# A change to a kernel

A Trainium2 kernel in Tile. Each change is traced through the code before it is run; then its result is given, and at the end why.

## The inputs

From the reference program:

~~~python
D_MODEL = 1024
BATCH = 1
SEQ = 512
DEPTH = 1
ML_HEADS = 4
ML_WIDTH = D_MODEL
ML_HEAD_DIM = ML_WIDTH // ML_HEADS
ML_CHUNK = 64
CONV_WIDTH = 4
FOX_HEADS = 8
FOX_WIDTH = D_MODEL
FOX_HEAD_DIM = FOX_WIDTH // FOX_HEADS
Q_BLOCK = 128
POOL_GROUPS = 4
POOL_WIDTH = D_MODEL
POOL_GROUP_DIM = POOL_WIDTH // POOL_GROUPS
POOL_WINDOWS = (2, 4, 8, 16)
N_BRANCH = 3
EPS = 1e-6
SPLIT_SIZES = ((ML_WIDTH,) * 5 + (ML_HEADS,) * 2 + (FOX_WIDTH,) * 4 + (FOX_HEADS,)
               + (POOL_WIDTH,) * 2 + (N_BRANCH * D_MODEL,))
N_IN = sum(SPLIT_SIZES)
SPLIT_POINTS = tuple(np.cumsum(SPLIT_SIZES)[:-1].tolist())
kernel_name = "hybrid_mlstm_fox_pool_gated"
_first_inputs = setup_inputs
_narrow_inputs = setup_inputs
~~~

The reference program's inputs, by name, type and shape:

~~~text
x: float32 [1, 512, 1024]
norm_g: float32 [1, 1024]
w_in: float32 [1, 1024, 14352]
conv_w: float32 [1, 4, 2048]
ml_bi: float32 [1, 4]
ml_bf: float32 [1, 4]
ml_norm_g: float32 [1, 1024]
fox_bf: float32 [1, 8]
pool_w: float32 [1, 4, 256, 256]
pool_scale: float32 [1, 1024]
w_branch: float32 [1, 3, 1024, 1024]
w_out: float32 [1, 1024, 1024]
final_g: float32 [1024]
~~~

## The kernel

This version passes the check below. Parts that the changes do not touch are left out, as marked.

~~~python
import contextlib
import concourse.bass as bass
import concourse.tile as tile
from concourse import mybir
from concourse.masks import make_identity
F32 = mybir.dt.float32
F32R = mybir.dt.float32r
AF = mybir.ActivationFunctionType
ALU = mybir.AluOpType
AX = mybir.AxisListType
P = 128
S = 512
D = 1024
KT = D // P
NT = S // P
AH = 4
BH = 8
WINDOWS = (2, 4, 8, 16)
# ... lines 19 to 37 stand in the diff
        if g % 2 == 0:
            u += [("pw", g // 2)]
        if g == 0:
            for d in range(KT):
                u += [("g", 0, d), ("wb", 0, d)]
    for hp in range(BH // 2):
        for h in (2 * hp, 2 * hp + 1):
            if h % 2:
                u += [("bv", hp, 0), ("bv", hp, 1)]
            u += [("bq", h), ("bk", h), ("bz", h)]
        if hp == 0:
            for d in range(KT):
                u += [("g", 2, d), ("wb", 2, d)]
    u += [("g", 1, d) for d in range(KT)] + [("wb", 1, d) for d in range(KT)]
    for e in range(2):
        for kp in range(4):
            u += [("wo", e, kp)]
    return u
VG = 2 * P + 16
K0 = (0, 3, 6, 8)
def width(u):
    return (K0[u[1] + 1] - K0[u[1]]) * VG if u[0] == "av0" else D
class Units:
    def __init__(self, nc, pool, w, order):
        self.nc, self.pool, self.w, self.order = nc, pool, w, order
# ... lines 63 to 76 stand in the diff
        self.load(i + 1)
        raw = self.loaded[i]
# ... lines 79 to 87 stand in the diff
        assert self.order[i] == what, (i, self.order[i], what)
        assert i < len(self.ready), what
        self.taken += 1
        return self.ready[i]
    def done(self, n):
# ... lines 93 to 99 stand in the diff
        wp = ctx.enter_context(tc.tile_pool(name="wp", bufs=4))
        wk = ctx.enter_context(tc.tile_pool(name="wk", bufs=11))
        st = ctx.enter_context(tc.tile_pool(name="st", bufs=1))
        sm = ctx.enter_context(tc.tile_pool(name="sm", bufs=4))
        ps = ctx.enter_context(tc.tile_pool(name="ps", bufs=5, space=bass.MemoryType.PSUM))
        dr = ctx.enter_context(tc.tile_pool(name="dr", bufs=1, space=bass.MemoryType.DRAM))
        ctx.enter_context(tc.manual_schedule())
        units = Units(nc, wp, w, plan())
        def work(name, shape=(P, S), dt=F32):
            return wk.tile(list(shape), dt, tag="work", name=name)
        def big(name, shape=(P, D), dt=F32):
            return st.tile(list(shape), dt, tag="big", name=name, bufs=10)
        def mx(name):
            return ps.tile([P, S], F32, tag="mx", name=name, bufs=5)
        def pj(name):
            return ps.tile([P, S], F32, tag="pj", name=name, bufs=3)
        def split(hi, lo, full):
            nc.scalar.copy(out=hi, in_=full)
            nc.vector.tensor_tensor(out=lo, in0=full, in1=hi.bitcast(F32), op=ALU.subtract)
        def mm3(out_, a, b, start, stop):
            ah, al = a
            bh, bl = b
            nc.tensor.matmul(out_, lhsT=ah, rhs=bh, start=start, stop=False)
            nc.tensor.matmul(out_, lhsT=ah, rhs=bl, start=False, stop=False)
# ... lines 124 to 138 stand in the diff
        def rows_rstd(ss, n, name):
            r = sm.tile([P, 1], F32, tag="rstd", name=f"r_{name}")
            nc.scalar.activation(out=r, in_=ss, func=AF.Sqrt, bias=epsc, scale=1.0 / n)
# ... lines 142 to 247 stand in the diff
            vf = st.tile([P, 2 * P], F32, tag="vf", name=f"{what}f{i}", bufs=1)
            uv = []
            def mm(pr):
                if pr == 0:
                    for half in range(2):
                        uv.append([t_.rearrange("p (k c) -> p k c", c=2 * P)
                                   for t_ in units.take(what, i, half)])
                o = pj(f"{what}{i}_{pr}")
                for j in range(2):
                    sl = slice((2 * pr + j) * P, (2 * pr + j + 1) * P)
                    for k in range(KT):
                        wh, wl = uv[k // 4]
                        mm3(o[:, j * 256:(j + 1) * 256], (hT[0][:, k, sl], hT[1][:, k, sl]),
                            (wh[:, k % 4], wl[:, k % 4]), k == 0, k == KT - 1)
                return o
            def evac(pr, o):
                o2 = o.rearrange("p (t c) -> p t c", c=2 * P)
                split(vhi[:, 2 * pr:2 * pr + 2], vlo[:, 2 * pr:2 * pr + 2], o2)
                if pr:
                    nc.scalar.copy(out=vf, in_=o2[:, 1])
# ... lines 268 to 273 stand in the diff
        def gates1():
# ... lines 275 to 283 stand in the diff
            nc.scalar.activation(out=u_, in_=z, func=AF.Abs)
            nc.scalar.activation(out=u_, in_=u_, func=AF.Exp, scale=-1.0)
        def gates2():
            z, lp, u_, w_, r_ = [gr[k] for k in ("z", "lp", "u", "w", "r")]
            nc.vector.tensor_scalar(out=w_, in0=u_, scalar1=1.0, scalar2=None, op0=ALU.add)
            nc.scalar.activation(out=lp, in_=w_, func=AF.Ln)
            nc.vector.scalar_tensor_tensor(out=r_, in0=w_, scalar=-1.0, in1=u_, op0=ALU.add,
                                           op1=ALU.subtract)
            nc.scalar.activation(out=u_, in_=lp, func=AF.Exp, scale=-1.0)
        def gates3():
            n = 72
            z, lp, u_, w_, r_ = [gr[k] for k in ("z", "lp", "u", "w", "r")]
            nc.vector.tensor_tensor(out=r_, in0=r_, in1=u_, op=ALU.mult)
            nc.vector.tensor_tensor(out=r_, in0=lp, in1=r_, op=ALU.subtract)
            lf = w_
# ... lines 299 to 320 stand in the diff
            gr["a4"] = a4
        def gates4():
            tp = mx("tp_a")
            for t in range(NT):
                nc.tensor.transpose(tp[:, t * AH:(t + 1) * AH], gr["a4"][:, t * P:(t + 1) * P],
                                    ident[:AH, :AH])
            nc.vector.tensor_copy(out=aT, in_=tp[:, :NT * AH])
        def ys_tile(name):
            y = big(name, (P, 2, S), F32R)
            return y[:, 0], y[:, 1]
        PM = (slice(0, 512), slice(512, 896), slice(896, 1152))
        def pm_tiles(name):
            hi = st.tile([P, 1152], F32R, tag="pmh", name=f"{name}h", bufs=1)
            lo = st.tile([P, 1152], F32R, tag="pml", name=f"{name}l", bufs=1)
            return ([hi[:, s_] for s_ in PM], [lo[:, s_] for s_ in PM],
                    st.tile([P, P], F32, tag="pmf", name=f"{name}f", bufs=1))
        ysA, ysB, ysC = [], [], []
        def mlstm_head(h):
# ... lines 339 to 341 left out
            def bcast():
                env["nmb"] = nmb = work(f"nmb{h}")
                env["exb"] = exb = sm.tile([P, S], F32, tag="exb", name=f"exb{h}", bufs=1)
                nc.gpsimd.dma_start(out=nmb, in_=rows[h:h + 1, :].partition_broadcast(P))
                nc.gpsimd.dma_start(out=exb, in_=rows[4 + h:5 + h, :].partition_broadcast(P))
            def emat():
                nmb = env["nmb"]
                nmm = work(f"nmm{h}")
                nc.gpsimd.affine_select(out=nmm, in_=nmb, pattern=[[0, NT], [1, P]],
                                        compare_op=ALU.is_ge, fill=NEG, base=0, channel_multiplier=-1)
                e = st.tile([P, 1280], F32, tag="emat", name=f"e{h}", bufs=1)
                env["e"] = [e[:, s_] for s_ in PM] + [e[:, 1152:]]
                for sb in range(NT):
                    s0 = sb * P
                    ac = aT[:, sb * AH + h:sb * AH + h + 1]
                    es = env["e"][sb]
                    if sb < NT - 1:
                        nc.scalar.activation(out=es[:, P:], in_=nmb[:, s0 + P:], func=AF.Exp, bias=ac)
                    nc.scalar.activation(out=es[:, :P], in_=nmm[:, s0:s0 + P], func=AF.Exp, bias=ac)
# ... lines 361 to 367 stand in the diff
                                            scalar2=None, op0=ALU.mult)
                    for j in range(1, 4):
                        nc.vector.scalar_tensor_tensor(
                            out=acc[:, j:], in0=u_[:, :S - j], scalar=col(C_CONV, ci * 4 + 3 - j),
                            in1=acc[:, j:], op0=ALU.mult, op1=ALU.add)
                    accs[nm, c] = acc
                at(0, rest)
                if nm == "ak" and c == 1:
                    at(0, silus)
            def silus():
                for nm in ("aq", "ak"):
                    hi = st.tile([P, 2, S], F32R, tag=f"{nm}h", name=f"{nm}h{h}", bufs=1)
                    lo = st.tile([P, 2, S], F32R, tag=f"{nm}l", name=f"{nm}l{h}", bufs=1)
                    fl = st.tile([P, 2, P], F32, tag=f"{nm}f", name=f"{nm}f{h}", bufs=1)
                    qk[nm] = (hi, lo, fl)
                    for c in range(2):
                        acc = accs[nm, c]
                        nc.scalar.activation(out=acc, in_=acc, func=AF.Silu)
                        split(hi[:, c], lo[:, c], acc)
                        nc.gpsimd.tensor_copy(out=fl[:, c], in_=acc[:, S - P:])
            def scores():
                (qh, ql, qf), (kh, kl, kf) = qk["aq"], qk["ak"]
                os_ = []
                for sb in range(NT):
                    s0 = sb * P
                    o = mx(f"sA{h}_{sb}")
                    if sb < NT - 1:
                        for c in range(2):
                            mm3(o[:, s0:], (kh[:, c, s0:s0 + P], kl[:, c, s0:s0 + P]),
# ... lines 397 to 401 left out
                    os_.append(o)
                env["pm"] = ph, pl, pf = pm_tiles(f"pA{h}")
                for sb in range(NT):
                    e = env["e"][sb]
                    nc.vector.scalar_tensor_tensor(out=pf if sb == NT - 1 else e, in0=os_[sb][:, sb * P:],
                                                   scalar=1.0 / 16.0, in1=e, op0=ALU.mult, op1=ALU.mult)
                for sb in range(NT - 1):
                    split(ph[sb], pl[sb], env["e"][sb])
            def values():
                vhi, vlo, vf = env["v"]
                ph, pl, pf = env["pm"]
                den = mx(f"den{h}")
                for sb in range(NT):
# ... lines 415 to 418 left out
                    else:
                        nc.tensor.matmul(den[:, s0:], lhsT=ones, rhs=pf, start=False, stop=True)
                nums = []
                for c in range(2):
                    num = mx(f"num{h}{c}")
                    cl = slice(c * P, (c + 1) * P)
                    for sb in range(NT):
                        s0 = sb * P
                        if sb < NT - 1:
                            mm3(num[:, s0:], (vhi[:, sb, cl], vlo[:, sb, cl]), (ph[sb], pl[sb]),
                                sb == 0, False)
                        else:
                            nc.tensor.matmul(num[:, s0:], lhsT=vf[:, cl], rhs=pf, start=False, stop=True)
                    nums.append(num)
                dn = work(f"dn{h}")
                nc.scalar.activation(out=dn, in_=den, func=AF.Abs)
                nc.vector.tensor_tensor(out=dn, in0=dn, in1=env["exb"], op=ALU.max)
                nc.vector.reciprocal(out=dn, in_=dn)
                env["hs"] = hs = [work(f"h{h}{c}") for c in range(2)]
                for c in range(2):
                    nc.vector.tensor_tensor(out=hs[c], in0=nums[c], in1=dn, op=ALU.mult)
            def squares():
                hs = env["hs"]
                sq = [work(f"sq{h}{c}") for c in range(2)]
                for c in range(2):
                    nc.scalar.activation(out=sq[c], in_=hs[c], func=AF.Square)
                nc.gpsimd.tensor_tensor(out=sq[0], in0=sq[0], in1=sq[1], op=ALU.add)
                s2 = [work(f"s2{h}{i}", dt=F32R) for i in range(2)]
                split(s2[0], s2[1], sq[0])
                env["s2"] = s2
            def norms():
                sso = mx(f"ss{h}")
                nc.tensor.matmul(sso, lhsT=onesr, rhs=env["s2"][0], start=True, stop=False)
                nc.tensor.matmul(sso, lhsT=onesr, rhs=env["s2"][1], start=False, stop=True)
                rr = work(f"rr{h}")
                nc.scalar.activation(out=rr, in_=sso, func=AF.Sqrt, bias=epsc, scale=1.0 / 256.0)
                nc.vector.reciprocal(out=rr, in_=rr)
                env["rr"] = rr
            def outs():
                for c in range(2):
                    hh = env["hs"][c]
                    nc.vector.tensor_tensor(out=hh, in0=hh, in1=env["rr"], op=ALU.mult)
                    nc.vector.tensor_tensor(out=hh, in0=hh, in1=env["g"][:, c], op=ALU.mult)
# ... lines 462 to 496 stand in the diff
                at(2, squares)
# ... lines 498 to 506 stand in the diff
            wdw = WINDOWS[g]
            tg = "aq" if g % 2 == 0 else "ak"
            env = {}
            def cu(c, o):
                if c == 0:
                    env["dh"] = st.tile([P, 2, S], F32R, tag=f"{tg}h", name=f"dh{g}", bufs=1)
                    env["dl"] = st.tile([P, 2, S], F32R, tag=f"{tg}l", name=f"dl{g}", bufs=1)
                u_, a, b = [work(f"pb{g}{c}{i}", (P, S + PAD)) for i in range(3)]
                nc.gpsimd.memset(u_[:, :PAD], 0.0)
                nc.scalar.copy(out=u_[:, PAD:], in_=o)
                def rest():
                    cur, first, k = u_, 0, 1
                    while k < wdw:
                        nxt = a if cur is not a else b
                        first += k
                        nc.vector.tensor_tensor(out=nxt[:, first:], in0=cur[:, first:],
                                                in1=cur[:, first - k:S + PAD - k], op=ALU.add)
                        cur = nxt
                        k *= 2
                    pre = C_PRE + 15 * g
                    nc.vector.tensor_tensor(out=cur[:, PAD:PAD + wdw - 1], in0=cur[:, PAD:PAD + wdw - 1],
                                            in1=cs[:, pre:pre + wdw - 1], op=ALU.mult)
                    nc.vector.scalar_tensor_tensor(out=cur[:, PAD:], in0=cur[:, PAD:], scalar=1.0 / wdw,
                                                   in1=u_[:, PAD:], op0=ALU.mult, op1=ALU.subtract)
                    split(env["dh"][:, c], env["dl"][:, c], cur[:, PAD:])
                at(0, rest)
            def cz(c, o):
                env["z", c] = z = work(f"cz{g}{c}")
                nc.scalar.activation(out=z, in_=o, func=AF.Silu)
            for c in range(2):
                unit(("cu", 2 * g + c), lambda o, c=c: cu(c, o))
            unit(("cz", 2 * g), lambda o: cz(0, o))
            def mm():
                o = proj("cz", 2 * g + 1)
                if g % 2 == 0:
                    pw[:] = [t_.rearrange("p (g k c) -> p g k c", g=2, k=2)
                             for t_ in units.take("pw", g // 2)]
                env["py"] = []
                for c in range(2):
                    p_ = mx(f"py{g}{c}")
                    cl = slice(c * P, (c + 1) * P)
                    for k in range(2):
                        mm3(p_, (pw[0][:, g % 2, k, cl], pw[1][:, g % 2, k, cl]),
                            (env["dh"][:, k], env["dl"][:, k]), k == 0, k == 1)
                    env["py"].append(p_)
                return o
            def evac(o):
                cz(1, o)
                def rest():
                    for c in range(2):
                        z = env["z", c]
                        nc.vector.scalar_tensor_tensor(out=z, in0=env["py"][c],
                                                       scalar=col(C_PS, 2 * g + c), in1=z,
                                                       op0=ALU.mult, op1=ALU.mult)
                        yh, yl = ys_tile(f"yC{g}{c}")
                        split(yh, yl, z)
                        ysC.append((yh, yl))
                at(0, rest)
            step(mm, evac, 1 if g % 2 == 0 else 2)
        vB = [None]
        def fox_head(h):
            cl = slice((h % 2) * P, (h % 2 + 1) * P)
            tg = "aq" if h % 2 == 0 else "ak"
            env = {}
            def qk_out(c, o):
                if c == 0:
                    env["h"] = st.tile([P, 2, S], F32R, tag=f"{tg}h", name=f"qkh{h}", bufs=1)
                    env["l"] = st.tile([P, 2, S], F32R, tag=f"{tg}l", name=f"qkl{h}", bufs=1)
                    env["f"] = st.tile([P, 2, P], F32, tag=f"{tg}f", name=f"qkf{h}", bufs=1)
                    env["nf"] = sm.tile([P, S], F32, tag="exb", name=f"nfb{h}", bufs=1)
                    nc.gpsimd.dma_start(out=env["nf"], in_=rows[8 + h:9 + h, :].partition_broadcast(P))
                split(env["h"][:, c], env["l"][:, c], o)
                nc.scalar.copy(out=env["f"][:, c], in_=o[:, :P])
            def scores():
                qh, kh = env["h"][:, 0], env["h"][:, 1]
                ql, kl = env["l"][:, 0], env["l"][:, 1]
                os_ = []
                for i in range(NT):
                    n, q0 = (i + 1) * P, i * P
# ... lines 586 to 594 left out
                for i in range(NT):
                    n, q0 = (i + 1) * P, i * P
# ... lines 597 to 614 left out
            def turn():
                env["pm"] = ph, pl, pf = pm_tiles(f"pB{h}")
                for kb in range(NT):
                    q0 = kb * P
                    tp = mx(f"tpB{h}{kb}")
# ... lines 620 to 625 left out
            def values():
                vhi, vlo, vf = vB[0]
                ph, pl, pf = env["pm"]
                o = mx(f"oB{h}")
                for kb in range(NT):
                    q0 = kb * P
# ... lines 632 to 652 left out
        def g_step(n, d):
            def evac(o):
# ... lines 655 to 657 left out
        def wb_step(n, d, ys, first, last):
            def mm():
                hi, lo = [t_.rearrange("p (k c) -> p k c", c=P) for t_ in units.take("wb", n, d)]
                o = pj(f"yb{n}{d}")
                for k in range(KT):
                    mm3(o, (hi[:, k], lo[:, k]), ys[k], k == 0, k == KT - 1)
                return o
            def evac(o):
                g_ = gate[n, d]
                if first:
                    merged[d] = st.tile([P, S], F32, tag="mg", name=f"mg{d}", bufs=8)
# ... lines 669 to 702 left out
        def out_mm(o, t, k, u):
            wh, wl = [u_[:, (k % 2) * S:(k % 2 + 1) * S] for u_ in u]
            tl = slice(t * P, (t + 1) * P)
            mm3(o, (mh[:, k, tl], ml[:, k, tl]), (wh, wl), k == 0, k == KT - 1)
        def half(e, t, o):
            rt = res[t][:, e * S:(e + 1) * S]
            nc.vector.tensor_tensor(out=rt, in0=o, in1=rt, op=ALU.add)
            ss = sm.tile([P, 1], F32, tag="fss", name=f"fss{e}{t}", bufs=8)
            junk = work(f"fsq{e}{t}")
            nc.scalar.activation(out=junk, in_=rt, func=AF.Square, accum_out=ss)
            return rt, ss
        os_ = [mx(f"out0{t}") for t in range(NT)]
        for kp in range(4):
            def mm(kp=kp):
                u = units.take("wo", 0, kp)
                for t in range(NT):
                    for k in (2 * kp, 2 * kp + 1):
                        out_mm(os_[t], t, k, u)
            step(mm)
        for t in range(NT):
            rt, ss = half(0, t, os_[t])
            ss0.append(ss)
            nc.gpsimd.tensor_tensor(out=rt, in0=rt, in1=fgb[:, :S], op=ALU.mult)
        us = [units.take("wo", 1, kp) for kp in range(4)]
        for t in range(NT):
            o = mx(f"out1{t}")
            for k in range(KT):
                out_mm(o, t, k, us[k // 2])
            rt, ss = half(1, t, o)
            sst = sm.tile([P, 1], F32, tag="ss", name=f"fst{t}")
            nc.vector.tensor_tensor(out=sst, in0=ss0[t], in1=ss, op=ALU.add)
            r = rows_rstd(sst, D, f"f{t}")
            nc.vector.scalar_tensor_tensor(out=rt, in0=rt, scalar=r, in1=fgb[:, S:], op0=ALU.mult,
                                           op1=ALU.mult)
            nc.scalar.activation(out=res[t][:, :S], in_=res[t][:, :S], func=AF.Copy, scale=r)
            nc.sync.dma_start(out=out[t * P:(t + 1) * P, S:], in_=rt)
            nc.sync.dma_start(out=out[t * P:(t + 1) * P, :S], in_=res[t][:, :S])
SPLIT = (D,) * 5 + (AH,) * 2 + (D,) * 4 + (BH,) + (D,) * 2 + (3 * D,)
NAMES = ("aq", "ak", "av", "ao", "az", "ai", "af", "bq", "bk", "bv", "bz", "bf", "cu", "cz", "g")
def pack(np, w_in, pool_w, w_branch, w_out):
# ... lines 743 to 746 left out
    units = []
    for u in plan():
        kind = u[0]
        if kind in ("av", "bv"):
            c0 = off[kind] + u[1] * 256
            b = w_in[u[2] * 512:(u[2] + 1) * 512, c0:c0 + 256].reshape(4, P, 256)
        elif kind == "av0":
            k0, k1 = K0[u[1]], K0[u[1] + 1]
            r = slice(k0 * P, k1 * P)
            parts = [w_in[r, off["av"]:off["av"] + 2 * P], w_in[r, off["ai"]:off["ai"] + 2 * AH],
                     w_in[r, off["bf"]:off["bf"] + BH]]
            b = np.concatenate(parts, axis=1).reshape(k1 - k0, P, VG)
        elif kind == "pw":
            b = pool_w[2 * u[1]:2 * u[1] + 2].reshape(4, P, 256)
        elif kind == "wb":
            b = w_branch[u[1]][:, u[2] * P:(u[2] + 1) * P].reshape(KT, P, P)
        elif kind == "wo":
            b = w_out[u[2] * 256:(u[2] + 1) * 256, u[1] * S:(u[1] + 1) * S].reshape(2, P, S)
        else:
            c0 = off[kind] + (u[1] * D + u[2] * P if kind == "g" else u[1] * P)
            b = w_in[:, c0:c0 + P].reshape(KT, P, P)
        units.append(b.transpose(1, 0, 2).reshape(P, -1))
    w = np.zeros((len(units), P, D), np.float32)
    for i, b in enumerate(units):
        w[i, :, :b.shape[1]] = b
    return w
def kernel(x, norm_g, w_in, conv_w, ml_bi, ml_bf, ml_norm_g, fox_bf, pool_w, pool_scale,
           w_branch, w_out, final_g):
    import numpy as np
# ... lines 776 to 781 stand in the diff
    for g, wdw in enumerate(WINDOWS):
        for t in range(wdw - 1):
            cols[:, C_PRE + 15 * g + t] = wdw / (t + 1.0)
    cols[0:AH, C_GB] = ml_bi[0]
    cols[32:32 + AH, C_GB] = ml_bf[0]
# ... lines 787 to 795 stand in the diff
    args = [nc.dram_tensor(n, a.shape, F32, kind="ExternalInput").ap() for n, a in arrays.items()]
    o = nc.dram_tensor("out_y", (S, D), F32, kind="ExternalOutput").ap()
    with tile.TileContext(nc) as tc:
        trunk(tc, *args, o)
    r = run_bass_kernel_spmd(nc, [arrays], core_ids=[0])
    return r.results[0]["out_y"].reshape(1, S, D)
~~~

## The check

Each version is built for the chip and then run in the instruction-level simulator with its race detector on. The run must end, and the outputs must be finite and agree with the reference within bounds. A version can fail by a data race, a semaphore race, a deadlock, NaN or inf, wrong values, a read of memory that it has not written, or a refusal by the build. The simulator fills memory that was never written with NaN and refuses most reads of bytes that still belong to an earlier tile. Tile gives a tile its slot at its first write; tiles of one tag take their slots in the order in which the code first writes them, while other ready work may be reordered; a deadlock over slots is found when the kernel is built.

## Change 1, to the kernel above

~~~diff
--- before.py
+++ after.py
@@ -19,19 +19,19 @@
 EPS = 1e-6
 NEG = -3.0e38
 SLOTS = 4
-WARM = 9
-C_MNG = 0
-C_PS = 8
-C_CONV = 16
-C_PRE = 80
-C_GB = 140
-C_W = 141
+WARM = 13
+C_NG = 0
+C_MNG = 8
+C_PS = 16
+C_CONV = 24
+C_PRE = 88
+C_GB = 148
+C_W = 149
 def plan():
-    u = [("av0", 0), ("av0", 1), ("av0", 2)]
+    u = []
     for h in range(AH):
         u += [("aq", 2 * h), ("aq", 2 * h + 1), ("ak", 2 * h), ("ak", 2 * h + 1)]
-        if h:
-            u += [("av", h, 0), ("av", h, 1)]
+        u += [("av", h, 0), ("av", h, 1)] if h else [("av0", 0), ("av0", 1), ("av0", 2)]
         u += [("az", 2 * h), ("az", 2 * h + 1), ("ao", 2 * h), ("ao", 2 * h + 1)]
     for g in range(4):
         u += [("cu", 2 * g), ("cu", 2 * g + 1), ("cz", 2 * g), ("cz", 2 * g + 1)]
@@ -63,14 +63,19 @@
         self.loaded, self.ready = [], []
         self.taken = 0
         self.free = 0
-    def load(self, n):
+    def load(self, n, parts=1):
         while len(self.loaded) < min(n, len(self.order)):
             i = len(self.loaded)
             raw = self.pool.tile([P, D], F32, tag="wraw", name=f"wraw{i}", bufs=3)
             raw = raw[:, :width(self.order[i])]
-            self.nc.sync.dma_start(out=raw, in_=self.w[i][:, :width(self.order[i])])
             self.loaded.append(raw)
-    def split(self, eng=None):
+            if parts == 1:
+                self.fill(i, 0, 1)
+    def fill(self, i, part, parts):
+        n = width(self.order[i]) // parts
+        sl = slice(part * n, (part + 1) * n)
+        self.nc.sync.dma_start(out=self.loaded[i][:, sl], in_=self.w[i][:, sl])
+    def split(self, parts=1):
         nc, i = self.nc, len(self.ready)
         if i >= len(self.order):
             return
@@ -79,9 +84,15 @@
         n = width(self.order[i])
         hi = self.pool.tile([P, D], F32R, tag="whi", name=f"whi{i}", bufs=SLOTS)[:, :n]
         lo = self.pool.tile([P, D], F32R, tag="wlo", name=f"wlo{i}", bufs=SLOTS)[:, :n]
-        nc.scalar.copy(out=hi, in_=raw)
-        (eng or nc.vector).tensor_tensor(out=lo, in0=raw, in1=hi.bitcast(F32), op=ALU.subtract)
         self.ready.append((hi, lo))
+        def part(j):
+            sl = slice(j * n // parts, (j + 1) * n // parts)
+            nc.scalar.copy(out=hi[:, sl], in_=raw[:, sl])
+            nc.vector.tensor_tensor(out=lo[:, sl], in0=raw[:, sl], in1=hi[:, sl].bitcast(F32),
+                                    op=ALU.subtract)
+        if parts > 1:
+            return part
+        part(0)
         self.load(i + 3)
     def take(self, *what):
         i = self.taken
@@ -93,7 +104,7 @@
         self.free += n
         while len(self.ready) < min(self.free + SLOTS, len(self.order)):
             self.split()
-def trunk(tc, x, w, cols, ng, fg, out):
+def trunk(tc, x, xt_in, w, cols, fg, out):
     nc = tc.nc
     with contextlib.ExitStack() as ctx:
         const = ctx.enter_context(tc.tile_pool(name="const", bufs=1))
@@ -124,15 +135,16 @@
             nc.tensor.matmul(out_, lhsT=al, rhs=bh, start=False, stop=stop)
         todo = {}
         now = [0]
-        def at(delay, fn):
-            todo.setdefault(now[0] + delay, []).append(fn)
+        def at(delay, fn, late=False):
+            todo.setdefault(now[0] + delay, ([], []))[late].append(fn)
         def step(mm, evac=None, used=1):
             o = mm()
             if evac:
                 evac(o)
             units.done(used)
-            for fn in todo.pop(now[0], []):
-                fn()
+            while any(todo.get(now[0], ())):
+                here = todo[now[0]]
+                (here[0] or here[1]).pop(0)()
             now[0] += 1
         def col(base, i, n=P):
             return cs[:n, base + i:base + i + 1]
@@ -142,106 +154,104 @@
             r2 = sm.tile([P, 1], F32, tag="rstd", name=f"r2_{name}")
             nc.vector.reciprocal(out=r2, in_=r)
             return r2
+        cs = const.tile([P, C_W], F32, tag="cs", name="cs")
+        nc.scalar.dma_start(out=cs, in_=cols)
+        xT = [st.tile([P, S], F32, tag="mg", name=f"xT{k}", bufs=8) for k in range(KT)]
         xs = []
-        for t in range(NT):
+        def x_load(t):
             xt = big(f"x{t}")
             nc.sync.dma_start(out=xt, in_=x[t * P:(t + 1) * P, :])
             xs.append(xt)
-            units.load(min(t + 1, 3))
+        units.load(1, 2)
+        for k in range(KT):
+            if k in (0, 2):
+                units.fill(0, k // 2, 2)
+            if k == 4:
+                units.load(2)
+            nc.sync.dma_start(out=xT[k], in_=xt_in[k])
         epsc = const.tile([P, 1], F32, tag="eps", name="epsc")
         nc.gpsimd.memset(epsc, EPS)
         ones = const.tile([P, P], F32, tag="ones", name="ones")
         nc.gpsimd.memset(ones, 1.0)
-        grow = big("grow", (1, D))
-        nc.gpsimd.dma_start(out=grow, in_=ng)
-        cs = const.tile([P, C_W], F32, tag="cs", name="cs")
-        nc.gpsimd.dma_start(out=cs, in_=cols)
         warm = sm.tile([P, 1], F32, tag="warm", name="warm", bufs=1)
         nc.scalar.activation(out=warm, in_=epsc, func=AF.Sqrt)
         ident = const.tile([P, P], F32, tag="ident", name="ident")
         make_identity(nc, ident)
         onesr = const.tile([P, P], F32R, tag="onesr", name="onesr")
         nc.gpsimd.memset(onesr.bitcast(F32), 1.0)
-        gt = big("gt", (P, NT, 72))
-        nc.gpsimd.memset(gt, 0.0)
-        gon = big("gr_ones", (72, S))
-        nc.gpsimd.memset(gon, 1.0)
-        wps = pj("warm_ps")
-        for i in range(WARM):
+        wps = mx("warm_ps")
+        for _ in range(WARM):
             nc.tensor.matmul(wps[:, :P], lhsT=ones, rhs=ones, start=True, stop=True)
-        gb = [mx(f"gb{e}") for e in range(2)]
-        for e in range(2):
-            nc.tensor.matmul(gb[e], lhsT=ones[:1, :], rhs=grow[:, e * S:(e + 1) * S], start=True,
-                             stop=True)
         hT = [st.tile([P, KT, S], F32R, tag=f"hT{i}", name=f"hT{i}", bufs=1) for i in range(2)]
-        hn = [big(f"hn{t % 2}_{t}") if t < 2 else None for t in range(NT)]
-        v0 = (st.tile([P, NT, 2 * P], F32R, tag="vhi", name="av0hi", bufs=1),
-              st.tile([P, NT, 2 * P], F32R, tag="vlo", name="av0lo", bufs=1),
-              st.tile([P, 2 * P], F32, tag="vf", name="av0f", bufs=1))
-        rst = {}
+        hg = [big(f"hg{k}", (P, 2, S), F32R) for k in range(KT)]
+        hG = [[hg[k][:, i] for k in range(KT)] for i in range(2)]
+        def g_split(k):
+            hi, lo = hg[k][:, 0], hg[k][:, 1]
+            nc.scalar.activation(out=hi, in_=xT[k], func=AF.Copy, scale=col(C_NG, k))
+            nc.vector.scalar_tensor_tensor(out=lo, in0=xT[k], scalar=col(C_NG, k), in1=hi.bitcast(F32),
+                                           op0=ALU.mult, op1=ALU.subtract)
+        rcol = const.tile([P, NT], F32, tag="rcol", name="rcol")
+        rB = const.tile([P, S], F32, tag="rB", name="rB")
         def x_square(t):
-            if hn[t] is None:
-                hn[t] = big(f"hn{t}")
             ss = sm.tile([P, 1], F32, tag="ss", name=f"ss{t}")
-            nc.scalar.activation(out=hn[t], in_=xs[t], func=AF.Square, accum_out=ss)
-            rst[t] = rows_rstd(ss, D, f"x{t}")
-        def x_norm(t, e):
-            el = slice(e * S, (e + 1) * S)
-            nc.vector.scalar_tensor_tensor(out=hn[t][:, el], in0=xs[t][:, el], scalar=rst[t],
-                                           in1=gb[e], op0=ALU.mult, op1=ALU.mult)
-            tp = pj(f"tp{t}_{e}")
-            for j in range(4):
-                k = e * 4 + j
-                nc.tensor.transpose(tp[:, j * P:(j + 1) * P], hn[t][:, k * P:(k + 1) * P], ident)
-            return tp
-        def x_split(t, e, tp):
-            tp4 = tp.rearrange("p (k c) -> p k c", c=P)
-            hi, lo = [h_[:, e * 4:e * 4 + 4, t * P:(t + 1) * P] for h_ in hT]
-            split(hi, lo, tp4)
-        def v0_mm(t, us):
-            o = mx(f"av0_{t}")[:, :VG]
-            sl = slice(t * P, (t + 1) * P)
-            for k in range(KT):
-                j = k // 3
-                mm3(o, (hT[0][:, k, sl], hT[1][:, k, sl]),
-                    (us[j][0][:, k - K0[j]], us[j][1][:, k - K0[j]]), k == 0, k == KT - 1)
-            return o
-        def v0_out(t, o):
-            vhi, vlo, vf = v0
-            split(vhi[:, t], vlo[:, t], o[:, :2 * P])
-            for c, k, w_ in ((0, 0, AH), (AH, 32, AH), (2 * AH, 64, BH)):
-                nc.vector.tensor_copy(out=gt[:, t, k:k + w_], in_=o[:, 2 * P + c:2 * P + c + w_])
-            if t == NT - 1:
-                nc.scalar.copy(out=vf, in_=o[:, :2 * P])
-        us = []
-        x_square(0)
-        for t in range(NT):
-            if t < 3:
-                units.split(nc.gpsimd)
-                us.append([t_.rearrange("p (k c) -> p k c", c=VG) for t_ in units.take("av0", t)])
-            tps = [x_norm(t, e) for e in range(2)]
-            if t + 1 < NT:
-                x_square(t + 1)
-            for e in range(2):
-                x_split(t, e, tps[e])
-            if t >= 2:
-                o = v0_mm(t - 2, us)
-                v0_out(t - 2, o)
-        for t in (2, 3):
+            nc.scalar.activation(out=xs[t], in_=xs[t], func=AF.Square, accum_out=ss)
+            r = sm.tile([P, 1], F32, tag="rstd", name=f"r_x{t}")
+            nc.scalar.activation(out=r, in_=ss, func=AF.Sqrt, bias=epsc, scale=1.0 / D)
+            nc.vector.reciprocal(out=rcol[:, t:t + 1], in_=r)
+        def r_rows():
+            dg = work("rdiag")[:, :S]
+            for t in range(NT):
+                nc.vector.tensor_scalar(out=dg[:, t * P:(t + 1) * P], in0=ident, scalar1=rcol[:, t:t + 1],
+                                        scalar2=None, op0=ALU.mult)
+            o = mx("rB_ps")
+            for t in range(NT):
+                sl = slice(t * P, (t + 1) * P)
+                nc.tensor.matmul(o[:, sl], lhsT=ones, rhs=dg[:, sl], start=True, stop=True)
+            nc.scalar.copy(out=rB, in_=o)
+        def h_norm(k):
+            f = work(f"hn{k}")
+            nc.vector.scalar_tensor_tensor(out=f, in0=xT[k], scalar=col(C_NG, k), in1=rB, op0=ALU.mult,
+                                           op1=ALU.mult)
+            split(hT[0][:, k], hT[1][:, k], f)
+        first = [units.split(2)]
+        first[0](0)
+        g_split(0)
+        g_split(1)
+        first[0](1)
+        units.load(2)
+        g_split(2)
+        g_split(3)
+        first.append(units.split(2))
+        first[1](0)
+        first[1](1)
+        for k in range(4, KT):
+            g_split(k)
+        x_load(0)
+        units.load(3)
+        for t in range(1, NT):
+            x_load(t)
             if t == 2:
-                units.split()
-            o = v0_mm(t, us)
-            if t == 3:
-                units.done(3)
-            v0_out(t, o)
-        def proj(*what):
+                units.load(4)
+        def proj(*what, raw=False):
             hi, lo = [t_.rearrange("p (k c) -> p k c", c=P) for t_ in units.take(*what)]
             o = pj("_".join(str(s) for s in what))
+            h = hG if raw else [[h_[:, k] for k in range(KT)] for h_ in hT]
             for k in range(KT):
-                mm3(o, (hi[:, k], lo[:, k]), (hT[0][:, k, :], hT[1][:, k, :]), k == 0, k == KT - 1)
+                mm3(o, (hi[:, k], lo[:, k]), (h[0][k], h[1][k]), k == 0, k == KT - 1)
             return o
-        def unit(what, evac):
-            step(lambda: proj(*what), evac)
+        def unit(what, evac, raw=False):
+            step(lambda: proj(*what, raw=raw), evac)
+        def pair0():
+            ws = []
+            for c in range(2):
+                ws.append([t_.rearrange("p (k c) -> p k c", c=P) for t_ in units.take("aq", c)])
+            os_ = [mx(f"aq_{c}") for c in range(2)]
+            for kh in range(2):
+                for c in range(2):
+                    for k in range(4 * kh, 4 * kh + 4):
+                        mm3(os_[c], (ws[c][0][:, k], ws[c][1][:, k]), (hG[0][k], hG[1][k]), k == 0,
+                            k == KT - 1)
+            return os_
         def v_steps(what, i):
             vhi = st.tile([P, NT, 2 * P], F32R, tag="vhi", name=f"{what}hi{i}", bufs=1)
             vlo = st.tile([P, NT, 2 * P], F32R, tag="vlo", name=f"{what}lo{i}", bufs=1)
@@ -268,6 +278,36 @@
             step(lambda: mm(0), lambda o: evac(0, o), 0)
             step(lambda: mm(1), lambda o: evac(1, o), 2)
             return vhi, vlo, vf
+        def v0_steps():
+            vhi = st.tile([P, NT, 2 * P], F32R, tag="vhi", name="av0hi", bufs=1)
+            vlo = st.tile([P, NT, 2 * P], F32R, tag="vlo", name="av0lo", bufs=1)
+            vf = st.tile([P, 2 * P], F32, tag="vf", name="av0f", bufs=1)
+            gt = work("gt", (P, NT, 72))
+            gr["gt"] = gt
+            def mm():
+                nc.gpsimd.memset(gt, 0.0)
+                us = [[t_.rearrange("p (k c) -> p k c", c=VG) for t_ in units.take("av0", j)]
+                      for j in range(3)]
+                for t in range(NT):
+                    o = mx(f"av0_{t}")
+                    sl = slice(t * P, (t + 1) * P)
+                    for k in range(KT):
+                        j = k // 3
+                        mm3(o[:, :VG], (hG[0][k][:, sl], hG[1][k][:, sl]),
+                            (us[j][0][:, k - K0[j]], us[j][1][:, k - K0[j]]), k == 0, k == KT - 1)
+                    r = rcol[:, t:t + 1]
+                    nc.scalar.activation(out=vhi[:, t], in_=o[:, :2 * P], func=AF.Copy, scale=r)
+                    nc.vector.scalar_tensor_tensor(out=vlo[:, t], in0=o[:, :2 * P], scalar=r,
+                                                   in1=vhi[:, t].bitcast(F32), op0=ALU.mult,
+                                                   op1=ALU.subtract)
+                    for c, k, w_ in ((0, 0, AH), (AH, 32, AH), (2 * AH, 64, BH)):
+                        nc.vector.tensor_scalar(out=gt[:, t, k:k + w_],
+                                                in0=o[:, 2 * P + c:2 * P + c + w_], scalar1=r,
+                                                scalar2=None, op0=ALU.mult)
+                    if t == NT - 1:
+                        nc.scalar.activation(out=vf, in_=o[:, :2 * P], func=AF.Copy, scale=r)
+            step(mm, None, 3)
+            return vhi, vlo, vf
         rows = dr.tile([16, S], F32, tag="rows", name="rows")
         aT = const.tile([P, NT * AH], F32, tag="aT", name="aT")
         gr = {}
@@ -275,9 +315,12 @@
             n = 72
             o = mx("gates")[:n]
             for t in range(NT):
-                nc.tensor.transpose(o[:, t * P:(t + 1) * P], gt[:, t], ident)
-            for k in ("z", "lp", "u", "w", "r"):
-                gr[k] = big(f"gr_{k}", (n, S))
+                nc.tensor.transpose(o[:, t * P:(t + 1) * P], gr["gt"][:, t], ident)
+            for tag, n0, n1, sz in (("pmh", "z", "lp", 1152), ("pml", "u", "w", 1152),
+                                    ("emat", "r", "gon", 1280)):
+                t_ = st.tile([P, sz], F32, tag=tag, name=f"gr_{n0}", bufs=1)
+                gr[n0], gr[n1] = t_[:n, :S], t_[:n, S:2 * S]
+            nc.gpsimd.memset(gr["gon"], 1.0)
             z, lp, u_, w_, r_ = [gr[k] for k in ("z", "lp", "u", "w", "r")]
             nc.vector.tensor_scalar(out=z, in0=o, scalar1=cs[:n, C_GB:C_GB + 1], scalar2=None,
                                     op0=ALU.add)
@@ -299,22 +342,22 @@
             nc.vector.scalar_tensor_tensor(out=lf, in0=z, scalar=0.0, in1=r_, op0=ALU.min,
                                            op1=ALU.subtract)
             csum = lp
-            nc.vector.tensor_tensor_scan(out=csum, data0=gon[:n], data1=lf, initial=0.0, op0=ALU.mult,
+            nc.vector.tensor_tensor_scan(out=csum, data0=gr["gon"], data1=lf, initial=0.0, op0=ALU.mult,
                                          op1=ALU.add)
             nc.vector.tensor_scalar(out=w_[64:72], in0=csum[64:72], scalar1=-1.0, scalar2=None,
                                     op0=ALU.mult)
             nc.gpsimd.dma_start(out=rows[8:16], in_=w_[64:72])
-            b4 = big("gr_b4", (AH, S))
+            b4 = u_[:AH]
             nc.vector.tensor_copy(out=b4, in_=csum[32:36])
-            a4 = big("gr_a4", (AH, S))
+            a4 = z[:AH]
             nc.vector.tensor_tensor(out=a4, in0=z[:AH], in1=b4, op=ALU.subtract)
             m4 = r_[:AH]
             nc.vector.tensor_tensor_scan(out=m4, data0=a4, data1=a4, initial=0.0, op0=ALU.max,
                                          op1=ALU.max)
-            nm = u_[:AH]
+            nm = csum[:AH]
             nc.vector.tensor_scalar(out=nm, in0=m4, scalar1=-1.0, scalar2=None, op0=ALU.mult)
             nc.gpsimd.dma_start(out=rows[0:4], in_=nm)
-            mt = z[:AH]
+            mt = b4
             nc.vector.tensor_tensor(out=mt, in0=b4, in1=m4, op=ALU.add)
             nc.scalar.activation(out=mt, in_=mt, func=AF.Exp, scale=-1.0)
             nc.gpsimd.dma_start(out=rows[4:8], in_=mt)
@@ -361,7 +404,10 @@
             def conv(nm, c, o):
                 ci = (0 if nm == "aq" else 8) + 2 * h + c
                 u_ = work(f"cu{nm}{h}{c}")
-                nc.scalar.copy(out=u_, in_=o)
+                if h:
+                    nc.scalar.copy(out=u_, in_=o)
+                else:
+                    nc.vector.tensor_tensor(out=u_, in0=o, in1=rB, op=ALU.mult)
                 def rest():
                     acc = work(f"cv{nm}{h}{c}")
                     nc.vector.tensor_scalar(out=acc, in0=u_, scalar1=col(C_CONV, ci * 4 + 3),
@@ -462,35 +508,54 @@
                     yh, yl = ys_tile(f"yA{h}{c}")
                     split(yh, yl, hh)
                     ysA.append((yh, yl))
+            def scaled(o, name):
+                if h:
+                    return o
+                u_ = work(name)
+                nc.vector.tensor_tensor(out=u_, in0=o, in1=rB, op=ALU.mult)
+                return u_
             def zgate(c, o):
                 if c == 0:
                     env["g"] = st.tile([P, 2, S], F32, tag="gA", name=f"gA{h}", bufs=1)
-                nc.scalar.activation(out=env["g"][:, c], in_=o, func=AF.Silu)
+                nc.scalar.activation(out=env["g"][:, c], in_=scaled(o, f"azs{c}"), func=AF.Silu)
             def ogate(c, o):
                 sg = work(f"sg{h}{c}")
-                nc.scalar.activation(out=sg, in_=o, func=AF.Sigmoid)
+                nc.scalar.activation(out=sg, in_=scaled(o, f"aos{c}"), func=AF.Sigmoid)
                 nc.vector.scalar_tensor_tensor(out=env["g"][:, c], in0=sg, scalar=col(C_MNG, 2 * h + c),
                                                in1=env["g"][:, c], op0=ALU.mult, op1=ALU.mult)
             if h == 0:
-                env["v"] = v0
+                def start():
+                    for t in range(NT):
+                        x_square(t)
+                    r_rows()
+                    for c in range(2):
+                        conv("aq", c, env["q0"][c])
+                def mm0():
+                    env["q0"] = pair0()
+                step(mm0, None, 2)
+                at(0, start)
+                unit(("ak", 0), lambda o: at(0, lambda: conv("ak", 0, o)), raw=True)
+                unit(("ak", 1), lambda o: conv("ak", 1, o), raw=True)
                 at(0, gates1)
                 at(1, gates2)
                 at(2, gates3)
                 at(3, gates4)
                 at(3, bcast)
-                at(5, emat)
-                at(6, scores)
-                at(8, values)
-                at(9, squares)
-                at(10, norms)
-                at(11, outs)
+                at(4, emat)
+                at(5, scores)
+                at(7, values)
+                at(8, squares)
+                at(9, norms)
+                at(10, outs, late=True)
+                for i in range(4):
+                    at(i, lambda i=i: (h_norm(2 * i), h_norm(2 * i + 1)))
+                env["v"] = v0_steps()
             else:
-                at(0, bcast)
-                at(1, emat)
-            for nm in ("aq", "ak"):
-                for c in range(2):
-                    unit((nm, 2 * h + c), lambda o, nm=nm, c=c: conv(nm, c, o))
-            if h:
+                at(2 if h == 1 else 0, bcast)
+                at(3 if h == 1 else 1, emat)
+                for nm in ("aq", "ak"):
+                    for c in range(2):
+                        unit((nm, 2 * h + c), lambda o, nm=nm, c=c: conv(nm, c, o))
                 at(1, scores)
                 env["v"] = v_steps("av", h)
                 at(1, values)
@@ -498,9 +563,9 @@
                 at(3, norms)
                 at(4, outs)
             for c in range(2):
-                unit(("az", 2 * h + c), lambda o, c=c: zgate(c, o))
+                unit(("az", 2 * h + c), lambda o, c=c: zgate(c, o), raw=h == 0)
             for c in range(2):
-                unit(("ao", 2 * h + c), lambda o, c=c: ogate(c, o))
+                unit(("ao", 2 * h + c), lambda o, c=c: ogate(c, o), raw=h == 0)
         PAD = 16
         pw = [None, None]
         def pool_group(g):
@@ -776,6 +841,7 @@
     import concourse.bacc as bacc
     from concourse.bass_utils import run_bass_kernel_spmd
     cols = np.zeros((P, C_W), np.float32)
+    cols[:, C_NG:C_NG + 8] = norm_g[0].reshape(8, P).T
     cols[:, C_MNG:C_MNG + 8] = ml_norm_g[0].reshape(8, P).T
     cols[:, C_PS:C_PS + 8] = pool_scale[0].reshape(8, P).T
     cols[:, C_CONV:C_CONV + 64] = conv_w[0].reshape(4, 16, P).transpose(2, 1, 0).reshape(P, 64)
@@ -787,9 +853,9 @@
     cols[64:64 + BH, C_GB] = fox_bf[0]
     arrays = {
         "x_in": np.ascontiguousarray(x[0]),
+        "x_turned": np.ascontiguousarray(x[0].T).reshape(KT, P, S),
         "w_units": pack(np, w_in[0], pool_w[0], w_branch[0], w_out[0]),
         "cols": cols,
-        "norm_g_in": np.ascontiguousarray(norm_g).reshape(1, D),
         "final_g_in": np.ascontiguousarray(final_g).reshape(1, D),
     }
     nc = bacc.Bacc("TRN2", target_bir_lowering=False, num_devices=1)
~~~

### Trace

1. The diff, hunk by hunk.
 - Constants: `C_NG` at 0 moves every column base by 8; `WARM` becomes 13. `plan()` moves av0 behind head 0's aq and ak.
 - `Units`: loads and splits may come in halves (tags wraw, whi, wlo).
 - `trunk` takes `xt_in`; `ng` goes. `at` and `step` get a late list.
 - The opening is rewritten: `xT` in tag mg, `hg` and `x` in tag big, `rcol` and `rB` in const, and `pair0` in mx.
 - `v0_steps` puts `gt` in the work tag.
 - Gates borrow pmh, pml and emat; `b4` and `a4` become aliases, and `nm` and `mt` now alias other tiles.
 - Head 0 projects from unnormalised `hG` and scales by `rB`. Delays change. The host adds `x_turned`.

2. Columns and arguments. The bases are 0, 8, 16, 24; 24+64=88, 88+60=148 and C_W=149. `cols[:, C_NG:C_NG + 8]` writes element (p,k)=norm_g[128k+p], matching `xT[k]`, which is x.T reshaped to (8,128,512). The arrays run x, x_turned, w, cols, final_g, then out, which is the signature's order. Closed.

3. Half loads. `units.load(1, 2)` appends raw0 without a DMA; `fill(0, 0, 2)` and `fill(0, 1, 2)` write columns 0-511 and 512-1023. `load(2)` has parts 1, so it fills raw1. `first[0](0)` and `first[0](1)` read exactly those halves of raw0, and `first[1]` covers raw1. `split(2)` omits `load(i + 3)`, but explicit `load(3)` and `load(4)` follow, and `load(i + 1)` stands at the top of each split. No raw column is read before its fill.

4. Unit order. Takes are aq0, aq1, ak0, ak1, av0 0-2, az, az, ao, ao, as in `plan`. Two units are ready at `pair0`; `done(2)` makes six ready; after ak1 free=4 and eight are ready, enough for av0's three (units 4, 5, 6). Unit 4's whi slot is unit 0's, whose matmuls are already written. Closed.

5. Big tag: ten slots. First writes run hg0..hg7, x0, x1, then x2 and x3. Are two slots missing? All hg live until the ao projections at step 7, so x2 must get x0's slot. `x_square(0)` squares x0 in place, and no later printed line reads `xs`, so x0 is freed there. That line stands in `start`, later in the code than x2's DMA.
 Could this close a circle? On sync, raw3's DMA (`if t == 2: units.load(4)`) stands behind x2. On ScalarE the split of unit 3 (from `done(2)`) stands before `x_square(0)`. With each queue held strictly in code order: x2 waits for the square, the square for split 3, split 3 for raw3, and raw3 for x2.
 But only first writes within one tag keep code order; other ready work may be moved. Raw3 is another tag, its slot was freed by split 0, and the square needs only x0 and `epsc`. Either may pass. No data dependency joins x2 to raw3. The circle is therefore one of queue order, not of slots; `tc.manual_schedule()` leaves some doubt, carried forward.

6. Start values. `start` is registered after the `mm0` step, so it runs at now=1. It makes four rcol columns, then `r_rows`: dg=diag(r), ones.T@dg gives rB[p,s]=r[s]. Four start=True matmuls share one bank at disjoint columns. Each is a single-matmul group, and the Trainium skill's PSUM page says first_mm clears bits over the bank, not data; nothing accumulates there. Correct.

7. Convolutions. todo[1] is start, conv ak0, then the rests: rB is written before each `in1=rB`. Step 2 runs conv ak1, its rest, then `silus`, by which time all four accs exist. `pair0` keeps aq_0 and aq_1 in different banks, k==0 starts and k==7 stops each. VectorE takes one PSUM input and one SBUF input. Closed.

8. av0 at step 3. `gt` is memset before its column slices 0-3, 32-35 and 64-71, and gates1 transposes it in the same step's todo. rcol dates from step 1. vhi=r·o and vlo=r·o-vhi give the same split as before. Scaling by r commutes with the projection, so the values agree.

9. Gates. r/gon, z/lp and u/w sit in separate halves of three tiles; gon is memset before the scan. `b4 = u_[:AH]`: u was last read by `r_*u`. `a4` overwrites z after lf used it. `nm = csum[:AH]` touches rows 0-3; rows 32-35 and 64-71 were already read. `mt = b4` is updated in place after a4 read it. gates4 reads a4 at step 6; pmh is next written at scores, step 8. emat is rewritten at step 7, after gates3 at 5. Every paired SBUF operand begins at partition 0. Sound.

10. Single-slot tags across heads. Head 0: bcast 6, emat 7, scores 8, values 10, squares 11, norms 12, outs 13. Head 1's bcast is at 10, listed behind values, so exb is free. Head 1's emat is at 11, silus (aqh, akh) at 11 after scores 8, vhi at 12 after values 10, and gA at 14 after outs. In step 13 outs runs from the late list, after head 1's scores. yA takes big slots released by step 7.

11. Work slots: eleven. Peak at step 11: three cv, one cu, two h, nmb1, two sq and two s2, exactly 11. Then sq frees; nmm brings 10, and the last cv 11. It fits. PSUM: mx holds aq_0, aq_1 and rB_ps early, then av0 tiles freed one by one; pj holds at most three.

12. hT and mg. `h_norm` fills hT pairs at steps 3, 4, 5 and 6; the first normalised projection is head 1 at step 8. `merged` first uses mg later, after xT's last read at 6.

13. Space, visible bytes per partition: wp 45056, wk 23232, big 40960, hT 32768, v tags 9216, pm 9728, emat 5120, aq/ak 18432, gA 4096, mg 16384; total 204992. sm adds about 2592. const adds 1536 for ones, ident and onesr, 608 for cs, 128 for eps, aT and rcol together, and 2048 for rB. The total is 211904 against about 212,800. Unseen tags could spend the remaining 900 or so; whether any exist is left out.

14. Weighing. Values, aliases and delays hold. The riskiest new access is x2's DMA into a slot freed only by the later `x_square(0)`; the in-place Square, the last reader of x0, closes it provided raw3's load or the square may be moved ahead. Should order be strict, a build-time deadlock would come first; the space margin ranks behind. A pass is forecast, with real doubt on the big tag.

Verdict before the run: it passes the check (chance of passing: 66 in 100).

### Result

The version deadlocked.

~~~text
DeadlockException: Deadlock detected!
Tile x2_173 (needed by I-174, InstDMACopy from kernel.py::163) is waiting for a slot of tag 'big' of pool 'st' (bufs=10); all of that tag's slots are held by hg0_129, hg1_130, hg2_131, hg3_132, hg4_133, hg5_134, hg6_135, hg7_136, x0_167, x1_171.
If the tiles on a line above must be live at the same time, raise bufs= for their tag or give some of them another tag.
  line 864, in kernel: with tile.TileContext(nc) as tc:
~~~

## Trying a fix

Step 5 found the circle: x2_173 needs one of big's 10 slots, held by hg0-hg7, x0_167 and x1_171, while `x_square(0)` stands behind splits whose raw loads follow x2 on sync. Raws 4 to 6 do too. x2 and x3 must load after the squares.

~~~diff
--- before.py
+++ after.py
@@ -229,8 +229,6 @@
         x_load(0)
         units.load(3)
-        for t in range(1, NT):
-            x_load(t)
-            if t == 2:
-                units.load(4)
+        x_load(1)
+        units.load(4)
         def proj(*what, raw=False):
             hi, lo = [t_.rearrange("p (k c) -> p k c", c=P) for t_ in units.take(*what)]
@@ -528,4 +526,6 @@
                     for t in range(NT):
                         x_square(t)
+                        if t + 2 < NT:
+                            x_load(t + 2)
                     r_rows()
                     for c in range(2):
~~~

x2 now follows the last read of x0, and x3 that of x1; each load precedes its own square. Raws 0 to 8 are issued before `start`, each after the split that frees its slot, so queue order closes no circle. The big count stays 10. The work tag still peaks at exactly 11. Hidden risks are the estimated 900 or so spare bytes, left-out lines and races over the aliased gate rows. Chance of passing: 83 in 100.

The patched version passed the check.

The run confirms the circle is gone and that no second fault stood behind it; the patched version was not run on a chip. It cures the fault. x2 and x3 now queue behind raw8, whose slot waits for split 5, hence for `pair0`. "must load after the squares" is too strong: x2 needs square 0 only, x3 square 1. "Raws 0 to 8" is right: `done(2)` in the first step runs splits 2 to 5, the next step's `units.done` runs split 6 ahead of `start`, and split 6 ends with `load(9)`; of these, raws 0 to 2 take fresh slots. In the failed version raws 3 to 8 all followed x2 on sync, but only raws 3 to 6 were needed by splits that stand before `start`.

## Why change 1 failed

Under `tc.manual_schedule()` each engine keeps the written order, as the build's refusal bears out, so a tile that reuses a slot needs the releasing reader written first, or at least not behind work that waits for the new tile. Before the change the four `x` loads were the first writes of tag `big`, and they found ten empty slots.

On a chip. The build stops while the instructions are being ordered, so no program exists and nothing reaches a chip.

The trace in hindsight. Step 5 had every link of the circle and then dismissed it with "Either may pass." The printed line `ctx.enter_context(tc.manual_schedule())` pointed to written order, and the step kept it only as a doubt.

Its sentence "The circle is therefore one of queue order, not of slots" is false as a division: the wait at x2 is for a slot, and queue order closes the circle. Its ground, that no data dependency joins raw3 to x2, did not settle the case, because both stand in one sync queue. It also stopped at raw3. Splits 4 and 5 stand before `start` as well, and raws 4 and 5 also follow x2 on sync, so moving raw3's load alone would not have been enough.

Step 14 repeated the assumption and weighed it as a pass, though its ranking held: a deadlock at the build came first. The slot count of step 5, the work count of step 11 and the sum of step 13 hold, and the patched version passed with them.

To carry over. When a change moves the last reader of a tile later, moves a first write earlier or adds tiles to a tag, under `tc.manual_schedule()`, count the tag's slots at each first write and check that the releasing reader is written before it. If it is not, follow the engine queues for a circle and treat one as a deadlock.
